# A change to a kernel

A Trainium2 kernel in raw Bass. Each change is traced through the code before it is run; then its result is given, and at the end why.

## The inputs

From the reference program:

~~~python
D_MODEL = 2048
BATCH = 1
SEQ = 256
DEPTH = 1
DEC_BATCH = 8
DEC_SEQ = 4
PAST_LEN = 1024
PAGE_SIZE = 128
HEAD_DIM = 64
MIX_A = D_MODEL // 2
H_A = MIX_A // HEAD_DIM
DIL_GROUPS = ((128, 1), (512, 4), (2048, 16))
WIN_MAX = 2048
N_BUCKETS = 32
MAX_DISTANCE = 2048
MIX_B = D_MODEL - MIX_A
H_B = 4
DV_B = MIX_B // H_B
DK_B = DV_B // 2
KEY_B = H_B * DK_B
GATE_RANK = 16
GATE_TAU = 16.0
GLA_CHUNK = 16
D_FF = ((8 * D_MODEL // 3 + 255) // 256) * 256
CONV_W = 3
EPS = 1e-6
ATTN_SCALE = HEAD_DIM ** -0.5
SPLIT_SIZES = (MIX_A, MIX_A, MIX_A, KEY_B, KEY_B, MIX_B, MIX_B, GATE_RANK)
IN_COLS = sum(SPLIT_SIZES)
kernel_name = 'hybrid_dilated_gla_convffn_step'
_drawn_inputs = setup_inputs
def setup_inputs(seed: int = 0) -> dict:
    key = jax.random.key(seed)
    ks = jax.random.split(key, 25)
    nrm = lambda i, shape, scale: scale * jax.random.normal(ks[i], shape, jnp.float32)
    gain = lambda i, shape: 1.0 + nrm(i, shape, 0.05)
    wbuf = min(WIN_MAX, PAST_LEN)
    return {
        'x_prompt': nrm(0, (BATCH, SEQ, D_MODEL), 1.0),
        'x_sample': nrm(1, (DEC_BATCH, DEC_SEQ, D_MODEL), 1.0),
        'cache_k_win': nrm(2, (DEPTH, DEC_BATCH, wbuf, H_A, HEAD_DIM), 1.0),
        'cache_v_win': nrm(3, (DEPTH, DEC_BATCH, wbuf, H_A, HEAD_DIM), 1.0),
        'state_gla': nrm(4, (DEPTH, DEC_BATCH, H_B, DK_B, DV_B), 1.0),
        'state_conv': nrm(5, (DEPTH, DEC_BATCH, CONV_W - 1, D_FF), 1.0),
        'c_prompt': nrm(6, (BATCH, D_MODEL), 1.0),
        'c_sample': nrm(7, (DEC_BATCH, D_MODEL), 1.0),
        'rel_bias': nrm(8, (N_BUCKETS, H_A), 0.5),
        'norm1_g': gain(9, (DEPTH, D_MODEL)),
        'norm2_g': gain(10, (DEPTH, D_MODEL)),
        'w_ada': nrm(11, (DEPTH, D_MODEL, 6 * D_MODEL), 0.5 * D_MODEL ** -0.5),
        'b_ada': nrm(12, (DEPTH, 6 * D_MODEL), 0.02),
        'w_in': nrm(13, (DEPTH, D_MODEL, IN_COLS), D_MODEL ** -0.5),
        'q_norm_g': gain(14, (DEPTH, HEAD_DIM)),
        'k_norm_g': gain(15, (DEPTH, HEAD_DIM)),
        'w_gate2': nrm(16, (DEPTH, GATE_RANK, KEY_B), GATE_RANK ** -0.5),
        'b_gate2': nrm(17, (DEPTH, KEY_B), 0.1),
        'a_out_g': gain(18, (DEPTH, HEAD_DIM)),
        'gla_out_g': gain(19, (DEPTH, DV_B)),
        'w_out': nrm(20, (DEPTH, D_MODEL, D_MODEL), D_MODEL ** -0.5),
        'w_up': nrm(21, (DEPTH, D_MODEL, 2 * D_FF), D_MODEL ** -0.5),
        'conv_w': nrm(22, (DEPTH, CONV_W, D_FF), CONV_W ** -0.5),
        'conv_b': nrm(23, (DEPTH, D_FF), 0.02),
        'w_down': nrm(24, (DEPTH, D_FF, D_MODEL), D_FF ** -0.5),
    }
def setup_inputs(seed=0):
    import zlib
    import numpy as np
    out = dict(_drawn_inputs(seed))
    spreads = {}
    factors = {'q_norm_g': 5.875, 'a_out_g': 5.344, 'gla_out_g': 8.0, 'conv_b': 27.297}
    for name, (base, spread) in spreads.items():
        noise = np.random.default_rng([zlib.crc32(name.encode()), seed]).standard_normal(out[name].shape)
        drawn = base * np.exp(spread * noise) if base else spread * noise
        out[name] = __import__('jax').numpy.asarray(drawn.astype(out[name].dtype))
    for name, factor in factors.items():
        out[name] = (out[name] * factor).astype(out[name].dtype)
    return out
~~~

## The kernel

This version passes the check below. Parts that the changes do not touch are left out, as marked.

~~~python
import math
from contextlib import ExitStack
import concourse.bass as bass
import numpy as np
from concourse import mybir
F32 = mybir.dt.float32
F32R = mybir.dt.float32r
ACT = mybir.ActivationFunctionType
ALU = mybir.AluOpType
AX_X = mybir.AxisListType.X
P = 128
D = 2048
SEQ = 256
NB, TS = 8, 4
NS = NB * TS
TOK = SEQ + NS
PAST = 1024
H_A, HD = 16, 64
PAIRS = H_A // 2
H_B, DK, DV = 4, 128, 256
RANK = 16
D_FF = 5632
EPS = 1e-6
TAU = 16.0
KD = D // P
# ... lines 26 to 52 left out
def constants():
    parts = []
    def add(name, a):
# ... lines 56 to 68 left out
    add("own_batch", np.tile((a[:, None] // TS == np.arange(NB)[None]).astype(np.float32), (P // NS, 1)))
# ... lines 70 to 72 left out
    add("mult_p", np.tile(multiplicity(dist), (H_A, 1)))
# ... lines 74 to 90 left out
    def step(self, name):
        assert self.names[self.at] == name, (self.names[self.at], name)
        self.at = (self.at + 1) % len(self.names)
        return self.sem, 1
    def upto(self, name, turn=0):
        return self.sem, (turn + 1) * len(self.names) + self.names.index(name) + 1
def build(nc, a, o, bias_rows, bias_full):
    ctx = ExitStack()
    with ctx:
# ... lines 100 to 109 left out
        xT = sb("xT", [P, KD, TOK])
# ... lines 111 to 116 left out
        con = sb("con", [P, keep])
# ... lines 118 to 134 left out
        kcT = sb("kcT", [P, 8, CK + NS])
        ps = ctx.enter_context(nc.psum_tensor("ps", [P, 8, 512], F32))
        def cview(name, rows=P):
            at, n = CONST_LAYOUT[name]
            return con[0:rows, at:at + n]
        ident, halves, ones = cview("ident"), cview("halves"), cview("ones")
        causal, causal_s, own_batch = cview("causal"), cview("causal_s", NS), cview("own_batch")
        sum_groups = cview("sum_groups")
        projf = proj[:, :, :].rearrange("p n c -> p (n c)")
        xr = projf[:, 0:3 * D].rearrange("p (t d) -> p t d", t=3)
        crow = projf[0:NC9, 6144:6144 + D]
        vrow = projf[:, 8192:8704].rearrange("p (t d) -> p t d", t=4)
        c0, cn = CONST_LAYOUT["hot_p"][0], CONST_LAYOUT["mult_s"]
        temp = projf[:, 8704:8704 + cn[0] + cn[1] - c0]
        def tview(name, rows):
            at, n = CONST_LAYOUT[name]
# ... lines 151 to 157 stand in the diff
        btab = work[0:H_A, 0:512]
        rs = work[:, 656:944]
        bias_s = work[:, 1248:2016]
        wglr = qkS[:, 0:256].rearrange("p (k c) -> p k c", k=KD)
        stat = work[:, 2016:2032]
        def scratch(lo, g, n):
            v = projf[:, lo:lo + g * n]
# ... lines 165 to 170 left out
        krows_s, vrows_s = projf[0:NS, pr0 + 2112:pr0 + 2240], work[0:NS, 1024:1152]
        bias_p = work[:, 0:1024].rearrange("p (j e c) -> p j e c", j=2, e=2)
        kv0 = 8 * TOK
        qd = projf[:, kv0:kv0 + 512]
        sc = projf[:, kv0 + 1856:kv0 + 2528]
        orow = projf[:, kv0 + 2528:kv0 + 3040]
        vrow_s = projf[0:NS, kv0 + 3296:kv0 + 4320]
        sT = work[:, 0:768].rearrange("p (t c) -> p t c", t=6)
        s0 = ring[:, :, 2048:2560].rearrange("p s (e v) -> p s e v", e=2)
# ... lines 180 to 229 left out
        x_in = [sem(f"x_half_in{n}") for n in range(2)]
# ... lines 231 to 233 left out
        btab_out, slant_out = sem("bias_table_out"), sem("bias_slant_out")
# ... lines 235 to 243 left out
        st = lambda name, *names: Steps(sem(name), *names)
        PT_ = st("prep_tensor", *(f"x{k}" for k in range(6)), "c", "x6", "x7", "vectors",
                 *(f"x{k}" for k in range(8, KD)), "bias_p", "bias_s")
        PV_ = st("prep_vector", *(f"x{k}" for k in range(6)), "c", "x6", "x7", "vectors",
# ... lines 248 to 257 stand in the diff
        NG = [st("norm1_groups", "m", "s", "r0", "r1", "r2", "r3"), st("norm2_groups", "m", "s", "t0", "t1", "t2", "t3")]
        NS_ = [st("norm1_scale", "scale"), st("norm2_scale", "scale")]
        NL = [st("norm1_lower", "l0", "l1", "l2", "l3"), st("norm2_lower", "l0", "l1", "l2", "l3")]
# ... lines 261 to 271 left out
        TV = st("pair_vector", "ms", "q", "k", "samples", "krows", "vrows", "biased",
                "max", "recip", "norm")
        TA = st("pair_scalar", "ln", "rs", "exp", "probT")
# ... lines 275 to 291 left out
        RA = st("gla_scalar", "abs", "exp", "ln", "eq", "eqs", "eks", "ekd", "ekds", "dec", "vrows",
# ... lines 293 to 333 left out
        UNITS = list(range(24, 40, 2))
# ... lines 335 to 389 left out
        def _(sp):
            def ada_load(s):
                i, at = s // 8, 512 * (s // 8) + D * (s // 4 % 2)
                place, slot, _ = ada_home(s)
# ... lines 394 to 399 left out
            def half_loads(w, columns, chunks, which=range(8)):
                for s in which:
                    sp.wait_ge(lo_done, chunks + 2 * s - 6)
                    half_load(w, s, columns[s // 2], s % SLOTS)
            def in_load(w):
                if w < 2:
                    sp.wait_ge(raw_used, w + 1)
                else:
                    sp.wait_ge(lo_done, CH_IN + 2 * w - 2)
# ... lines 409 to 415 left out
            def out_half(w):
                n, c = out_chunk(2 * w)
                if w >= 2:
                    sp.wait_ge(lo_done, CH_OUT + 2 * w - 2)
                half_load(w_out, c // 2, 256 * n, out_slab(w)[0])
            def gate_load(q):
                at = 5 * D + 512 * (q // 4)
                src = w_ada[:, 4 * (q % 4):4 * (q % 4) + 4, at:at + 512]
                spare, at, _ = gate_home(q)
                if spare:
                    if q >= 10:
                        sp.wait_ge(raw_used, RAW_OUT + q - 3)
                    sp.dma_start(gate_rows[:, at], src).then_inc(gate_in[at], 16)
                else:
                    if q >= 4:
                        sp.wait_ge(raw_used, RAW_OUT + q - 1)
                    sp.dma_start(slab(at, 4, 512), src).then_inc(full[at], 16)
            sp.dma_start(con[:, :], a["tables"][:, 0:keep]).then_inc(con_in, 16)
            for n in range(2):
                cols = slice(D // 2 * n, D // 2 * n + D // 2)
                sp.dma_start(xr[:, 0:2, cols], a["x_prompt"][0].rearrange("(t p) d -> p t d", p=P)[:, :, cols]
                             ).then_inc(x_in[n], 16)
                sp.dma_start(xr[0:NS, 2, cols], a["x_sample"].rearrange("b t d -> (b t) d")[:, cols]).then_inc(x_in[n], 16)
            for s in range(8):
                ada_load(s)
            in_load(0)
            in_load(1)
            for s in range(2):
# ... lines 444 to 451 stand in the diff
            sp.wait_ge(s0_out, 128)
            def cache_rows(g, u, half, values):
                cache = a["cache_v_win" if values else "cache_k_win"][0]
                batch = bass.ds(g * 2 + u // 2, 1)
# ... lines 456 to 458 left out
            def key_load(g, u):
                far, near = cache_rows(g, u, 1 - u % 2, False)
                sp.dma_start(slab(u, KT, 512)[:, 0, :], far).then_inc(far_in[u], 16)
                sp.dma_start(slab(u, KT, 512)[:, 1:KT, :], near).then_inc(full[u], 16)
            def key_loads(g, us):
                for u in us:
                    sp.wait_ge(*ST.upto(f"k{8 * (1 - u % 2) + 5 + u // 2 * 2}", g - 1))
                    key_load(g, u)
            def first_keys():
                for u in (1, 3):
                    sp.wait_ge(raw_used, RAW_OUT - 1 + u // 2)
                    key_load(0, u)
                for u in (0, 2):
                    sp.wait_ge(lo_done, CH_OUT - 2 + u)
# ... lines 473 to 475 left out
            def value_loads(g, near_tiles=KT - 1):
                sp.wait_ge(*SO.upto("v", g - 1))
                for u in range(4):
                    far, near = cache_rows(g, u, u % 2, True)
                    sp.dma_start(values_view(u)[:, 0, :], far).then_inc(vals_in[u], 16)
                    sp.dma_start(values_view(u)[:, 1:1 + near_tiles, :], near[:, 0:near_tiles]).then_inc(vals_in[u], 16)
            def last_value_loads():
                for u in range(4):
                    near = cache_rows(NB // 2 - 1, u, u % 2, True)[1]
                    sp.dma_start(values_view(u)[:, 3:KT, :], near[:, 2:KT - 1]).then_inc(last_vals_in, 16)
            first_keys()
            sp.wait_ge(used, CH_OUT + BUFS)
# ... lines 488 to 496 left out
            sp.wait_ge(*ST.upto("k15", 3))
# ... lines 498 to 504 left out
            sp.wait_ge(*OV.upto("gla_lo"))
# ... lines 506 to 510 left out
            for s in (0, 2):
                sp.wait_ge(lo_done, CH_UP - 2 + s)
                half_load(w_up, s, columns[s // 2], s)
            for s in (1, 3):
                sp.wait_ge(raw_used, RAW_OUT + 5 + s // 2)
# ... lines 516 to 525 left out
            with sp.Fori(0, 4) as i:
                for s in range(8):
                    kg, h = s // 2, s % 2
                    sp.wait_ge(lo_done, i * 24 + (CH_DOWN + 6 * kg + 3 * h - 6))
# ... lines 530 to 533 left out
        def _(pool):
# ... lines 535 to 551 left out
            pool.wait_ge(*PV_.upto("bias_p"))
            pool.dma_start(bias_rows[:, :], btab).then_inc(btab_out, 16)
            pool.wait_ge(btab_out, 16)
            pool.wait_ge(*AT.upto("turn_b", 2))
# ... lines 556 to 569 stand in the diff
                pool.dma_start(o["new_gla_p"][h], stp).then_inc(stp_out, 16)
                pool.wait_ge(*RV.upto("state1", h))
# ... lines 572 to 577 stand in the diff
                    p = i * 2 + j
                    if j == 0:
                        pool.wait_ge(*TQ.upto("squares", i * 2))
# ... lines 581 to 583 left out
                    pool.dma_start(bias_p[:, j], by_head[:, bass.ds(p * 2, 2), :]).then_inc(biasp_in[j], 16)
                    pool.wait_ge(*TV.upto("krows", p))
                    pool.sem_inc(pool_turns, 1)
                    cols = bass.ds(p * P, P)
# ... lines 588 to 605 left out
            def history(j, i):
                pool.dma_start(hrow[:, j], hist[:, bass.ds(i * 512, 512)]).then_inc(hist_in[j], 16)
            def conv_rows(i):
                pool.wait_ge(*FA.upto("rows", i))
                pool.sem_inc(pool_turns, 1)
                pool.dma_start(o["new_conv_p"][:, bass.ds(i * 512, 512)], crows[0:2]).then_inc(conv_out, 16)
                pool.dma_start(o["new_conv_s"][:, bass.ds(i * 512, 512)], crows[2:18]).then_inc(conv_out, 16)
# ... lines 613 to 631 left out
        def _(pe):
            mm, turn = nc.tensor.matmul, nc.tensor.transpose
            for s_ in (PT_, *NT, AT, BT, GT, TS_, TT, ST, SO, RT, OT, FT, DT):
# ... lines 635 to 642 stand in the diff
                    last = turn(ps[:, 4, NC9 * k:NC9 * k + NC9], crow[:, P * k:P * k + P], ident[0:NC9, 0:NC9])
                last.then_inc(*PT_.step("c"))
            def vectors():
                pe.wait_ge(vec_in, 16 * 15)
                pe.wait_ge(*PV_.upto("c"))
                for t, (n, c) in enumerate(((128, 0), (88, 128), (88, 216), (9, 304))):
                    last = turn(ps[:, 4, c:c + n], vrow[0:n, t, :], ident[0:n, 0:n])
                last.then_inc(*PT_.step("vectors"))
            def x_turns(k):
                if k in (0, 8):
                    pe.wait_ge(x_in[k // 8], 32)
                if k >= 3:
                    pe.wait_ge(*PV_.upto(f"x{k - 3}"))
                for t in range(3):
                    n = P if t < 2 else NS
                    last = turn(ps[:, k % 3, P * t:P * t + n], xr[0:n, t, P * k:P * k + P], ident[0:n, 0:n])
                last.then_inc(*PT_.step(f"x{k}"))
            def biases():
                pe.wait_ge(temp_in, 32)
                pe.wait_ge(rel_in, 64)
                pe.wait_ge(*PV_.upto("x15"))
                mm(ps[0:H_A, 0, :], relb[0:NBUCK, :], tview("hot_p", NBUCK), start=True,
                   stop=True).then_inc(*PT_.step("bias_p"))
                pe.wait_ge(*PV_.upto("rel_rows"))
# ... lines 667 to 680 stand in the diff
                    last = mm(ps[:, 4, 0:TOK], ones, sq2[n % 2][:, k, :], start=(n + k == 0), stop=(n + k == 8))
                last.then_inc(*NT[1].step(f"s{n}"))
            def ada_slab(bank, s, rows):
                for k in range(4):
                    last = mm(ps[32 * k:32 * k + 32, bank, :], c32[:, 4 * (s % 4) + k, :], rows[:, k, :],
                              start=(s % 4 == 0), stop=(s % 4 == 3))
                last.then_inc(raw_used, 1)
            def ada_turn(bank):
                pe.sem_inc(row_turns, 1)
                for n in range(4):
                    last = mm(ps[:, bank, NC9 * n:NC9 * n + NC9], mrow[:, P * n:P * n + P], sum_groups, start=True, stop=True)
                return last
            def early_slab(s):
                i, half = s // 8, s // 4 % 2
                if i and s % 4 == 0:
                    pe.wait_ge(*AA.upto("rows_b" if half else "rows_a", i - 1))
                place, slot, landed = ada_home(s)
                pe.wait_ge((full, first_in, lead_in)[place][slot], landed)
                ada_slab(7 if half else 3, s, slab(slot, 4, 512) if place == 0 else (first_rows, lead_rows)[place - 1][slot])
            def early_turn(i, half):
                pe.wait_ge(*AA.upto("rows_b" if half else "rows_a", i))
# ... lines 702 to 729 stand in the diff
                return mm(out, w_lo, x_hi, start=False, stop=stop)
            def late_ada(r):
                G = r // 4
# ... lines 733 to 815 left out
            def head(h, r):
                if r == 0:
                    pe.wait_ge(*GA.upto("rows"))
                    pe.wait_ge(wg2_in, 16)
                    mm(ps[:, 7, 0:TOK], wg2[:, P * h:P * h + P], glrT, start=True, stop=True).then_inc(*RT.step("z"))
# ... lines 821 to 832 left out
                if r == 4:
                    pe.wait_ge(*RV.upto("ki0", h))
                    mm(ps[0:NS, 7, 384:384 + NS], ke, qe_own, start=True, stop=True).then_inc(*RT.step("att_s"))
# ... lines 836 to 842 left out
                if r == 5:
# ... lines 844 to 848 left out
                    mm(ps[:, 4, 0:DV], kdr[:, 1, :], vbr[:, 1, :], start=False, stop=True).then_inc(*RT.step("state"))
# ... lines 850 to 873 left out
                if r == 8:
                    pe.wait_ge(*RA.upto("sq", h))
# ... lines 876 to 878 left out
                    last.then_inc(*RT.step("sum"))
            def pair(p, r):
                if r == 0:
                    pe.wait_ge(*TQ.upto("squares", p))
                    pe.wait_ge(*RN.upto("o1", H_B - 1))
# ... lines 884 to 903 left out
                if r == 4:
                    pe.wait_ge(*TV.upto("norm", p))
# ... lines 906 to 909 left out
                if r == 5:
                    pe.wait_ge(*TA.upto("probT", p))
                    if p + 1 < PAIRS:
                        pe.wait_ge(*TV.upto("ms", p + 1))
# ... lines 914 to 917 left out
            pe.wait_ge(*PV_.upto("bias_s"))
            pe.wait_ge(*NM[0].upto("ms"))
# ... lines 920 to 969 left out
            def probabilities(g):
                pe.wait_ge(*SV.upto("norm", g))
# ... lines 972 to 974 left out
                turn(ps[0:NS, 7, P:2 * P], sc[:, CK:CK + NS], ident).then_inc(*SO.step("probT"))
# ... lines 976 to 1019 left out
            def head_sums(n):
                pe.wait_ge(*OA.upto(f"sq{n}"))
# ... lines 1022 to 1062 left out
            pe.wait_ge(*NM[1].upto("ms"))
# ... lines 1064 to 1126 left out
        def _(act):
            f = nc.scalar.activation
            for r, name in ((slice(0, 1), "c_prompt"), (slice(1, NC9), "c_sample")):
                act.dma_start(crow[r, :], a[name]).then_inc(c_in, 16)
            for s_ in (PA_, *NA, *NH, CA, AA, BS, GA, TA, SA, SK[0], RA, RS, OA, FA, DA):
# ... lines 1132 to 1152 stand in the diff
                    act.wait_ge(*NG[0].upto(f"r{k}", j))
                    f(hhi[:, t, :], hraw[:, t, :], ACT.Copy).then_inc(*NH[0].step(f"h{k}"))
            def norm2_hi(j):
# ... lines 1156 to 1187 left out
            def spent(i, chunks, j):
                act.wait_ge(used, i * 16 + (chunks + BUFS + j))
            def ada_rows(i, half):
# ... lines 1191 to 1200 stand in the diff
            for j in range(1, 4):
                in_hi(j)
            def lead_load(a):
                place, slot, _ = ada_home(8 + a)
                dst = slab(slot, 4, 512) if place == 0 else lead_rows[slot]
                at = 512 * (1 + a // 8) + D * (a // 4 % 2)
# ... lines 1207 to 1209 left out
            def late_load(r):
                at, slot = 2 * D + 512 * (r // 4), late_slab(r)[0]
# ... lines 1212 to 1214 left out
            def early_copy(j):
                act.wait_ge(used, CH_IN + BUFS + j + 1)
                act.wait_ge(*PV_.upto("bias_s"))
                f(proj[:, UNITS[j % 8], :], ps[:, early_banks(j)[0], 0:TOK], ACT.Copy).then_inc(tile_a, 1)
            def tile_copy(n):
                act.wait_ge(used, CH_IN + BUFS + 4 * n + 4)
                if n == R0:
                    act.wait_ge(*RN.upto("o1", H_B - 1))
# ... lines 1223 to 1231 left out
            def head(h, r):
# ... lines 1233 to 1238 left out
                if r == 1:
# ... lines 1240 to 1242 left out
                    f(ex, ex, ACT.Exp, scale=-1.0).then_inc(*RA.step("exp"))
                    act.wait_ge(*RA.upto("exp", h))
                    f(ex, ex, ACT.Ln, bias=1.0).then_inc(*RA.step("ln"))
                if r == 3:
                    act.wait_ge(*RV.upto("dd", h))
                    f(qp, qp, ACT.Exp, scale=1 / TAU).then_inc(*RA.step("eq"))
                    f(qe, cums, ACT.Exp, scale=1 / TAU).then_inc(*RA.step("eqs"))
                    f(ke, cums, ACT.Exp, scale=-1 / TAU).then_inc(*RA.step("eks"))
                    f(kd[:, 0:SEQ], cum, ACT.Exp, scale=-1 / TAU, bias=rb[:, 8:9]).then_inc(*RA.step("ekd"))
                    f(kd[:, SEQ:TOK], kd[:, SEQ:TOK], ACT.Exp, scale=1 / TAU).then_inc(*RA.step("ekds"))
                    f(dec, cums.rearrange("p (b t) -> p b t", t=TS)[:, :, TS - 1], ACT.Exp,
                      scale=1 / TAU).then_inc(*RA.step("dec"))
# ... lines 1255 to 1257 left out
                    f(vbr[0:NS, 2, :], ps[0:NS, 6, 0:256], ACT.Copy).then_inc(*RA.step("vrows"))
# ... lines 1259 to 1271 left out
                if r == 7:
# ... lines 1273 to 1275 left out
                    last.then_inc(*RA.step("sq"))
                if r == 9:
                    act.wait_ge(*RN.upto("ms", h))
                    f(rso, rso, ACT.Ln).then_inc(*RA.step("lnr"))
                    act.wait_ge(*RA.upto("lnr", h))
                    f(rso, rso, ACT.Exp, scale=-0.5).then_inc(*RA.step("rs"))
            def pair(p, r):
                if r == 1:
                    act.wait_ge(*TV.upto("ms", p))
                    f(rsqk, rsqk, ACT.Ln).then_inc(*TA.step("ln"))
                    act.wait_ge(*TA.upto("ln", p))
                    f(rsqk, rsqk, ACT.Exp, scale=-0.5).then_inc(*TA.step("rs"))
# ... lines 1288 to 1336 left out
            def softmax(g):
                act.wait_ge(*SV.upto("max", g))
                f(sc, sc, ACT.Exp, bias=stat[:, 0:1], accum_out=stat[:, 1:2]).then_inc(*SA.step("exp"))
            def probabilities(g):
# ... lines 1341 to 1344 left out
                f(sT[0:NS, 5, :], ps[0:NS, 7, P:2 * P], ACT.Copy).then_inc(*SA.step("probT"))
# ... lines 1346 to 1370 left out
            for n in range(2):
                f(proj[:, 8 + 4 * n:12 + 4 * n, :], proj[:, 4 * n:4 * n + 4, :], ACT.Square).then_inc(*OA.step(f"sq{n}"))
# ... lines 1373 to 1375 left out
            for n in range(2):
                m = proj[:, 8 + 4 * n:12 + 4 * n, :]
                act.wait_ge(*OV.upto(f"ms{n}"))
                f(m, m, ACT.Ln).then_inc(*OA.step(f"ln{n}"))
            for n in range(2):
                m = proj[:, 8 + 4 * n:12 + 4 * n, :]
                act.wait_ge(*OA.upto(f"ln{n}"))
                f(m, m, ACT.Exp, scale=-0.5).then_inc(*OA.step(f"rs{n}"))
# ... lines 1384 to 1387 left out
            for j in range(5, 32 + LEAD):
                if j < 32:
                    hi_of(out_slab, CH_OUT, j)
                else:
                    hi(0, j - 32, SL_UP, CH_UP)
                if j in (9, 11, *range(15, 32, 4)):
# ... lines 1394 to 1400 stand in the diff
            for j in range(LEAD, 4):
                hi(0, j, SL_UP, CH_UP)
            for j in range(2, 4):
# ... lines 1404 to 1456 left out
            def out_rows(i):
                for t in range(3):
# ... lines 1459 to 1463 left out
                    m = P if t < 2 else NS
# ... lines 1465 to 1479 left out
        def _(dve):
            v = nc.vector
# ... lines 1482 to 1487 stand in the diff
                v.tensor_copy(xT[:, k, :], ps[:, k % 3, 0:TOK]).then_inc(*PV_.step(f"x{k}"))
            def rel_copies():
                v.memset(rel_rows, 0.0).then_inc(*PV_.step("zero_rel"))
                dve.wait_ge(*PV_.upto("zero_rel"))
# ... lines 1492 to 1499 left out
                last.then_inc(*PV_.step("rel_rows"))
            def biases():
                dve.wait_ge(*PT_.upto("bias_p"))
                v.tensor_tensor(btab, ps[0:H_A, 0, :], tview("mult_p", H_A), ALU.add).then_inc(*PV_.step("bias_p"))
                dve.wait_ge(*PT_.upto("bias_s"))
                ms = tview("mult_s", P)
                v.tensor_tensor(bias_s[:, 0:512], ps[:, 1, :], ms[:, 0:512], ALU.add)
                v.tensor_tensor(bias_s[:, 512:CK], ps[:, 2, 0:P], ms[:, 512:CK], ALU.add).then_inc(*PV_.step("bias_s0"))
                new = ps[:, 2, P:P + NS].rearrange("p (a c) -> p a c", a=1).to_broadcast([P, 4, NS])
                v.tensor_tensor(bias_s[:, CK:].rearrange("p (g c) -> p g c", g=4), new,
                                ms[:, CK:].rearrange("p (g c) -> p g c", g=4), ALU.add).then_inc(*PV_.step("bias_s"))
# ... lines 1511 to 1520 left out
            def late_mod(G):
# ... lines 1522 to 1525 left out
                v.tensor_tensor(modT[:, t:t + 4, :], src, bias.to_broadcast([P, 4, NC9]),
                                ALU.add).then_inc(*BV.step(f"mod{G % 2}"))
            def spent(i, chunks, j):
                dve.wait_ge(used, i * 16 + (chunks + BUFS + j))
            def mod(i):
                for t in (4 * i, KD + 4 * i):
                    src = ps[:, 5 + t // KD, 0:4 * NC9].rearrange("p (n c) -> p n c", n=4)
# ... lines 1533 to 1541 stand in the diff
                scale = modT[:, scl + k0:scl + k0 + m, :]
                v.scalar_tensor_tensor(out=scale, in0=scale, scalar=1.0, in1=gain, op0=ALU.add,
# ... lines 1544 to 1550 stand in the diff
                return hraw[:, k0:k0 + n, SEQ:TOK].rearrange("p k (b t) -> p k b t", t=TS)
            def by_batch(t, n):
                return modT[:, t:t + n, 1:NC9].rearrange("p k (b a) -> p k b a", a=1).to_broadcast([P, n, NB, TS])
            def norm2_scaled(n):
                if n == 0:
                    dve.wait_ge(*NS_[1].upto("scale"))
                dve.wait_ge(*UV.upto(f"u{n % 4}", n // 4))
                for k in (2 * n, 2 * n + 1):
                    v.tensor_scalar(hraw[:, k, 0:SEQ], xT[:, k, 0:SEQ], modT[:, 4 * KD + k, 0:1], None, ALU.mult)
                xs = xT[:, 2 * n:2 * n + 2, SEQ:TOK].rearrange("p k (b t) -> p k b t", t=TS)
                v.tensor_tensor(samples(2 * n, 2), xs, by_batch(4 * KD + 2 * n, 2), ALU.mult).then_inc(*NX.step(f"x{n}"))
            def norm2_samples(j):
                r = rs[:, SEQ:TOK].rearrange("p (a c) -> p a c", a=1).to_broadcast([P, 4, NS])
                hs = hraw[:, 4 * j:4 * j + 4, SEQ:TOK]
                v.tensor_tensor(hs, hs, r, ALU.mult).then_inc(*NG[1].step("m"))
            def norm2_shift(j):
                dve.wait_ge(*NG[1].upto("m", j))
                v.tensor_tensor(samples(4 * j, 4), samples(4 * j, 4), by_batch(3 * KD + 4 * j, 4),
                                ALU.add).then_inc(*NG[1].step("s"))
            def norm2_root(j, k):
                h = hraw[:, 4 * j + k, 0:SEQ]
                v.tensor_tensor(h, h, rs[:, 0:SEQ], ALU.mult).then_inc(*NG[1].step(f"t{k}"))
# ... lines 1573 to 1582 left out
            def norm_group(j):
# ... lines 1584 to 1586 left out
                dve.wait_ge(*NS_[0].upto("scale", j))
# ... lines 1588 to 1590 left out
                v.tensor_tensor(samples(4 * j, 4), samples(4 * j, 4), by_batch(4 * j, 4),
                                ALU.add).then_inc(*NG[0].step("s"))
                for k in range(4):
                    t = 4 * j + k
                    h = hraw[:, t, 0:SEQ]
                    v.tensor_scalar(h, h, modT[:, KD + t, 0:1], modT[:, t, 0:1], ALU.mult,
                                    ALU.add).then_inc(*NG[0].step(f"r{k}"))
# ... lines 1598 to 1610 left out
            for k in range(KD):
                x_copy(k)
                if k == 5:
                    dve.wait_ge(*PT_.upto("c"))
                    v.tensor_copy(c32[:, :, 0:NC9], ps[:, 4, 0:KD * NC9].rearrange("p (k c) -> p k c", k=KD)
                                  ).then_inc(*PV_.step("c"))
                if k == 7:
# ... lines 1618 to 1624 stand in the diff
            mod(0)
            norm_group(0)
            in_lo(0)
# ... lines 1628 to 1632 left out
            def early_copy(j):
                dve.wait_ge(used, CH_IN + BUFS + j + 1)
                for t in range(2):
                    tile, bank = UNITS[j % 8] + t, early_banks(j)[t]
                    if j < 8:
                        if t:
                            v.tensor_copy(proj[:, tile, :], ps[:, bank, 0:TOK]).then_inc(tile_v, 1)
                    else:
                        dve.wait_ge(tile_v if t else tile_a, j - 7)
                        v.tensor_tensor(proj[:, tile, :], ps[:, bank, 0:TOK], proj[:, tile, :],
                                        ALU.add).then_inc(tile_v if t else tile_a, 1)
# ... lines 1644 to 1656 left out
            def head(h, r):
# ... lines 1658 to 1666 left out
                if r == 1:
                    dve.wait_ge(*RT.upto("z", h))
                    v.tensor_scalar(zb, ps[:, 7, 0:TOK], small[:, BG + h:BG + h + 1], None,
                                    ALU.add).then_inc(*RV.step("z"))
                if r == 2:
                    dve.wait_ge(*RA.upto("ln", h))
# ... lines 1673 to 1676 left out
                    v.tensor_tensor_scan(cum, keep_g, ex, 0.0, ALU.mult, ALU.add).then_inc(*RV.step("cum"))
# ... lines 1678 to 1717 left out
                if r == 6:
                    dve.wait_ge(*RT.upto("att7", h))
                    v.tensor_tensor(attT, ps[:, 7, 0:384], causal, ALU.mult).then_inc(*RV.step("att"))
                    v.tensor_tensor(attS, ps[0:NS, 7, 384:384 + NS], causal_s, ALU.mult).then_inc(*RV.step("att_s"))
# ... lines 1722 to 1737 left out
                if r == 9:
                    dve.wait_ge(*RT.upto("sum", h))
                    v.tensor_scalar(rso, ps[:, 4, 0:TOK], 1 / DV, EPS, ALU.mult, ALU.add).then_inc(*RN.step("ms"))
                if r == 10:
                    dve.wait_ge(*RA.upto("rs", h))
# ... lines 1743 to 1752 left out
            def pair(p, r):
# ... lines 1754 to 1759 left out
                if r == 1:
                    dve.wait_ge(*TS_.upto("sums", p))
                    v.tensor_scalar(rsqk, ps[:, 4:6, 0:TOK], 1 / HD, EPS, ALU.mult, ALU.add).then_inc(*TV.step("ms"))
                if r == 2:
                    dve.wait_ge(*TA.upto("rs", p))
# ... lines 1765 to 1773 left out
                if r == 3:
                    dve.wait_ge(*TT.upto("kv_rows", p))
                    for g, (dst, dst_s, name) in enumerate(((krows, krows_s, "krows"), (vrows, vrows_s, "vrows"))):
                        dve.wait_ge(kv_stored, p + 1)
                        v.tensor_copy(dst, ps[:, 6 + g, 0:256].rearrange("p (t c) -> p t c", t=2))
                        v.tensor_copy(dst_s, ps[0:NS, 6 + g, 256:384]).then_inc(*TV.step(name))
# ... lines 1780 to 1795 left out
                if r == 4:
# ... lines 1797 to 1804 left out
                    last.then_inc(*TV.step("norm"))
# ... lines 1806 to 1837 left out
            dve.wait_ge(*PV_.upto("bias_s"))
# ... lines 1839 to 1869 left out
            def norm_scores(g):
# ... lines 1871 to 1873 left out
                v.tensor_scalar(sc, sc, stat[:, 2:3], None, ALU.mult).then_inc(*SV.step("norm"))
# ... lines 1875 to 1899 left out
            def head_means(n):
                dve.wait_ge(*OT.upto(f"sums{n}"))
                v.tensor_scalar(proj[:, 8 + 4 * n:12 + 4 * n, :], ps[:, 4:8, 0:TOK], 1 / HD, EPS, ALU.mult,
                                ALU.add).then_inc(*OV.step(f"ms{n}"))
# ... lines 1904 to 1913 left out
            for n in range(2):
                k = slice(4 * n, 4 * n + 4)
                dve.wait_ge(*OA.upto(f"rs{n}"))
# ... lines 1917 to 1925 left out
            def gated(gate, tile, psum, out, steps, n, i):
# ... lines 1927 to 1931 left out
                for m in range(2):
                    v.scalar_tensor_tensor(
# ... lines 1934 to 1936 left out
                        op0=ALU.mult, op1=ALU.add)
                dve.wait_ge(*steps.upto(f"s{n}", i))
                for m in range(2):
                    last = v.tensor_tensor(out(m)[:, SEQ:TOK], tmp[:, NS * m:NS * m + NS],
                                           xT[:, bass.ds(tile + m, 1), SEQ:TOK].rearrange("p a c -> p (a c)"), ALU.add)
                last.then_inc(*steps.step(f"u{n}"))
            def out_tiles(n):
# ... lines 1944 to 1946 left out
                gated(2 * KD, t, ps[:, 2 * (n % 2):2 * (n % 2) + 2, :],
                      lambda m, t=t: xT[:, t + m, :], UV, n % 4, n // 4)
            for j in range(5, 32 + LEAD):
# ... lines 1950 to 1953 left out
                if j in (9, 11) or j >= 13 and j % 4 == 1:
                    n = (j - 9) // 2 if j < 13 else (j - 5) // 4
                    out_tiles(n)
# ... lines 1957 to 1963 stand in the diff
                norm2_samples(j)
                if j:
                    norm2_lo(j - 1, 3)
# ... lines 1967 to 1976 left out
            v.memset(gpad[:, :, 0:2], 0.0).then_inc(*FZ.step("zero"))
            dve.wait_ge(*FZ.upto("zero"))
# ... lines 1979 to 2080 left out
def kernel(**inputs):
# ... lines 2082 to 2092 left out
    bias_rows = nc.dram_tensor("bias_rows", [H_A, 512], F32)
    bias_full = nc.dram_tensor("bias_full", [H_A, P, SEQ], F32)
# ... lines 2095 to 2102 left out
~~~

## The check

Each version is built for the chip and then run in the instruction-level simulator with its race detector on. The run must end, and the outputs must be finite and agree with the reference within bounds. A version can fail by a data race, a semaphore race, a deadlock, NaN or inf, wrong values, a read of memory that it has not written, or a refusal by the build. The simulator fills memory that was never written with NaN and refuses most reads of bytes that still belong to an earlier tile.

## Change 1, to the kernel above

~~~diff
--- before.py
+++ after.py
@@ -151,7 +151,9 @@
             return temp[0:rows, at - c0:at - c0 + n]
         relb = projf[:, 11300:11316]
         rel_rows = projf[:, 11328:11456]
-        sq = projf[:, 11520:13824].rearrange("p (j n c) -> p j n c", j=2, n=4)
+        x_squares = projf[:, 11520:12544]
+        diag = projf[:, 12544:12928].rearrange("p (t c) -> p t c", t=3)
+        x_sums, roots = projf[:, 12928:12934], projf[:, 12936:12939]
         sq2 = [work[:, t:t + 2 * TOK].rearrange("p (n c) -> p n c", n=2) for t in (0, 944)]
         lead_rows = [projf[:, t:t + 2048].rearrange("p (k c) -> p k c", k=4) for t in (KD * TOK, 40 * TOK)]
         hraw = projf[:, 0:KD * TOK].rearrange("p (n c) -> p n c", n=KD)
@@ -248,10 +250,10 @@
                  *(f"x{k}" for k in range(8, KD)), "zero_rel", "rel_rows", "bias_p",
                  "bias_s0", "bias_s")
         PA_ = st("prep_scalar", "silu_c")
-        NT = [st("norm1_tensor", "s0", "s1", "s2", "s3"), st("norm2_tensor", *(f"s{n}" for n in range(8)))]
-        NA = [st("norm1_scalar", "q0", "q1", "q2", "q3", "ln", "rs"),
+        NT = [st("norm1_tensor", "roots"), st("norm2_tensor", *(f"s{n}" for n in range(8)))]
+        NA = [st("norm1_scalar", *(f"q{n}" for n in range(6)), "ln", "rs"),
               st("norm2_scalar", *(f"q{n}" for n in range(8)), "ln", "rs")]
-        NM = [st(f"norm{n}_mean", "ms") for n in (1, 2)]
+        NM = [st("norm1_mean", "zero", "sum", "ms", "diag", "rs"), st("norm2_mean", "ms")]
         NX = st("norm2_scaled", *(f"x{n}" for n in range(8)))
         NP = st("norm1_rooted", *(f"t{j}" for j in range(4)))
         NH = [st("norm1_upper", "h0", "h1", "h2", "h3"), st("norm2_upper", "hs", "h0", "h1", "h2", "h3")]
@@ -444,8 +446,10 @@
                 sp.wait_ge(raw_used, s + 3)
                 ada_load(s + 8)
             sp.wait_ge(*PT_.upto("x15"))
+            sp.wait_ge(*NA[0].upto("q5"))
             ada_load(10)
-            sp.wait_ge(*NT[0].upto("s3"))
+            sp.wait_ge(*NT[0].upto("roots"))
+            sp.wait_ge(*NM[0].upto("diag"))
             ada_load(11)
             for w in range(2, 48):
                 in_load(w)
@@ -556,14 +560,15 @@
             pool.dma_start(wglr, w_in[:, :, 6144:6160]).then_inc(wglr_in, 16)
             pool.wait_ge(*CV.upto("glr_lo"))
             pool.dma_start(wg2, a["w_gate2"][0]).then_inc(wg2_in, 16)
-            slant = bass.AP(bias_rows[:, :].tensor, P - 1, [[512, H_A], [-1, P], [1, SEQ]])
-            pool.dma_start(bias_full[:, :, :], slant).then_inc(slant_out, 16)
-            pool.wait_ge(slant_out, 16)
+            def slant(h):
+                rows = bass.AP(bias_rows[:, :].tensor, 512 * 4 * h + P - 1, [[512, 4], [-1, P], [1, SEQ]])
+                pool.dma_start(bias_full[4 * h:4 * h + 4, :, :], rows).then_inc(slant_out, 16)
             s_in = a["state_gla"][0].rearrange("(s e) h k v -> k h e s v", e=2)
             s_out = o["new_gla_s"].rearrange("(s e) h k v -> k h e s v", e=2)
             for h in range(H_B):
                 if h:
                     pool.wait_ge(s0_out, 32 * h)
+                slant(h)
                 for e in range(2):
                     pool.dma_start(s0[:, :, e, :], s_in[:, h, e]).then_inc(s0_in, 16)
                 pool.wait_ge(*RA.upto("stp", h))
@@ -572,6 +577,7 @@
                 for e in range(2):
                     pool.dma_start(s_out[:, h, e], s0[:, :, e, :]).then_inc(s0_out, 16)
             pool.wait_ge(*RN.upto("o1", H_B - 1))
+            pool.wait_ge(slant_out, 16 * H_B)
             by_head = bias_full[:, :, :].rearrange("h p c -> p h c")
             with pool.Fori(0, PAIRS // 2) as i:
                 for j in range(2):
@@ -635,8 +641,6 @@
                 pe.sem_inc(s_.sem, len(s_.names))
             pe.sem_inc(used, BUFS)
             pe.wait_ge(con_in, 16)
-            for n in range(6):
-                mm(ps[:, 7, 0:256], ident, con[:, 0:256], start=True, stop=True)
             def condition_turns():
                 pe.wait_ge(*PA_.upto("silu_c"))
                 for k in range(KD):
@@ -667,14 +671,16 @@
                 mm(ps[:, 1, :], rel_rows, tview("hot_s", P)[:, 0:512], start=True, stop=True)
                 mm(ps[:, 2, 0:160], rel_rows, tview("hot_s", P)[:, 512:672], start=True,
                    stop=True).then_inc(*PT_.step("bias_s"))
-            def norm_sum(j):
-                pe.wait_ge(*NA[0].upto(f"q{j}"))
-                if j == 0:
-                    pe.wait_ge(*PV_.upto("vectors"))
-                for k in range(4):
-                    last = mm(ps[:, 4, 0:TOK], ones, sq[:, j % 2, k, :], start=(j + k == 0),
-                              stop=(j == 3 and k == 3))
-                last.then_inc(*NT[0].step(f"s{j}"))
+            def norm_roots():
+                pe.wait_ge(*NM[0].upto("diag"))
+                pe.wait_ge(*PV_.upto("vectors"))
+                for t in range(3):
+                    n = P if t < 2 else NS
+                    last = mm(ps[:, 4, P * t:P * t + n], ones[0:n, :], diag[0:n, t, 0:n], start=True, stop=True)
+                last.then_inc(*NT[0].step("roots"))
+            def idle_products(n):
+                for _ in range(n):
+                    mm(ps[:, 6, 0:256], ident, con[:, 0:256], start=True, stop=True)
             def norm2_sum(n):
                 pe.wait_ge(*NA[1].upto(f"q{n}"))
                 for k in range(2):
@@ -702,28 +708,27 @@
                 if half == 0:
                     pe.wait_ge(*AV.upto("mod", i - 1))
                 ada_turn(6 if half else 5).then_inc(*AT.step("turn_b" if half else "turn_a"))
+            idle_products(5)
             for k in range(8):
                 x_turns(k)
+                idle_products(1)
                 if k == 5:
                     condition_turns()
             vectors()
             for k in range(8, KD):
                 x_turns(k)
-            early_slab(0)
-            early_slab(1)
-            norm_sum(0)
-            early_slab(2)
-            norm_sum(1)
-            early_slab(3)
-            norm_sum(2)
+                idle_products(1)
+            for s in range(4):
+                early_slab(s)
+            norm_roots()
             early_slab(4)
-            norm_sum(3)
-            early_slab(5)
             biases()
             early_turn(0, 0)
-            early_slab(6)
-            early_slab(7)
+            for s in range(5, 8):
+                early_slab(s)
             early_turn(0, 1)
+            for _ in range(8):
+                mm(ps[:, 2, 0:256], ident, con[:, 0:256], start=True, stop=True)
             def three(out, w_hi, w_lo, x_hi, x_lo, start, stop):
                 mm(out, w_hi, x_hi, start=start, stop=False)
                 mm(out, w_hi, x_lo, start=False, stop=False)
@@ -1132,21 +1137,26 @@
                 act.sem_inc(s_.sem, len(s_.names))
             act.wait_ge(c_in, 32)
             f(crow, crow, ACT.Silu).then_inc(*PA_.step("silu_c"))
-            def norm_square(j):
-                act.wait_ge(*PV_.upto(f"x{4 * j + 3}"))
-                if j >= 2:
-                    act.wait_ge(*NT[0].upto(f"s{j - 2}"))
-                f(sq[:, j % 2], xT[:, 4 * j:4 * j + 4, :], ACT.Square).then_inc(*NA[0].step(f"q{j}"))
+            def norm_squares():
+                act.wait_ge(*NM[0].upto("zero"))
+                for n in range(2):
+                    act.wait_ge(x_in[n], 32)
+                    for t in range(3):
+                        m, q = P if t < 2 else NS, 3 * n + t
+                        if q:
+                            act.wait_ge(*NA[0].upto(f"q{q - 1}"))
+                        f(x_squares[0:m], xr[0:m, t, D // 2 * n:D // 2 * n + D // 2], ACT.Square,
+                          accum_out=x_sums[0:m, 2 * t + n:2 * t + n + 1]).then_inc(*NA[0].step(f"q{q}"))
             def norm2_square(n):
                 act.wait_ge(*UV.upto(f"u{n % 4}", n // 4))
                 if n >= 2:
                     act.wait_ge(*NT[1].upto(f"s{n - 2}"))
                 f(sq2[n % 2], xT[:, 2 * n:2 * n + 2, :], ACT.Square).then_inc(*NA[1].step(f"q{n}"))
-            def norm_root(n):
+            def root(n, r):
                 act.wait_ge(*NM[n].upto("ms"))
-                f(rs, rs, ACT.Ln).then_inc(*NA[n].step("ln"))
+                f(r, r, ACT.Ln).then_inc(*NA[n].step("ln"))
                 act.wait_ge(*NA[n].upto("ln"))
-                f(rs, rs, ACT.Exp, scale=-0.5).then_inc(*NA[n].step("rs"))
+                f(r, r, ACT.Exp, scale=-0.5).then_inc(*NA[n].step("rs"))
             def norm_hi(j):
                 for k in range(4):
                     t = 4 * j + k
@@ -1191,10 +1201,9 @@
                 act.wait_ge(raw_used, 8 * i + 4 * half + 4)
                 act.wait_ge(*AT.upto("turn_a" if half else "turn_b", i - 1 + half))
                 f(mrow[:, :], ps[:, 7 if half else 3, :], ACT.Copy).then_inc(*AA.step("rows_b" if half else "rows_a"))
-            for j in range(4):
-                norm_square(j)
+            norm_squares()
+            root(0, roots)
             ada_rows(0, 0)
-            norm_root(0)
             ada_rows(0, 1)
             in_hi(0)
             norm_hi(0)
@@ -1394,7 +1403,7 @@
                     norm2_square((j - 9) // 2 if j < 15 else (j - 7) // 4)
             norm2_square(7)
             act.wait_ge(stp_out, 64)
-            norm_root(1)
+            root(1, rs)
             late_rows(13)
             for j in range(2):
                 norm2_hi(j)
@@ -1482,6 +1491,7 @@
             for s_ in (PV_, *NM, *NG, *NS_, NP, *NL, CV, AV, BV, TQ, TV, TO, SQ, SV, SK[1], RV, RN, RG, OV, UV, NX, FV, FZ, DV_):
                 dve.sem_inc(s_.sem, len(s_.names))
             v.memset(c32[:, :, :], 0.0).then_inc(fill_c, 1)
+            v.memset(x_sums, 0.0).then_inc(*NM[0].step("zero"))
             dve.wait_ge(fill_c, 1)
             def x_copy(k):
                 dve.wait_ge(*PT_.upto(f"x{k}"))
@@ -1533,9 +1543,21 @@
                     bias = small[:, t + BA:t + BA + 4].rearrange("p (n a) -> p n a", a=1)
                     last = v.tensor_tensor(modT[:, t:t + 4, :], src, bias.to_broadcast([P, 4, NC9]), ALU.add)
                 last.then_inc(*AV.step("mod"))
-            def norm_mean(n, bank):
-                dve.wait_ge(*NT[n].upto("s7" if n else "s3"))
-                v.tensor_scalar(rs, ps[:, bank, 0:TOK], 1 / D, EPS, ALU.mult, ALU.add).then_inc(*NM[n].step("ms"))
+            def norm_roots():
+                dve.wait_ge(*NA[0].upto("q5"))
+                halves_of = x_sums.rearrange("p (t n) -> p t n", n=2)
+                v.tensor_tensor(roots, halves_of[:, :, 0], halves_of[:, :, 1], ALU.add).then_inc(*NM[0].step("sum"))
+                dve.wait_ge(*NM[0].upto("sum"))
+                v.tensor_scalar(roots, roots, 1 / D, EPS, ALU.mult, ALU.add).then_inc(*NM[0].step("ms"))
+                dve.wait_ge(*NA[0].upto("rs"))
+                for t in range(3):
+                    last = v.tensor_scalar(diag[:, t, :], ident, roots[:, t:t + 1], None, ALU.mult)
+                last.then_inc(*NM[0].step("diag"))
+                dve.wait_ge(*NT[0].upto("roots"))
+                v.tensor_copy(rs, ps[:, 4, 0:TOK]).then_inc(*NM[0].step("rs"))
+            def norm2_mean():
+                dve.wait_ge(*NT[1].upto("s7"))
+                v.tensor_scalar(rs, ps[:, 4, 0:TOK], 1 / D, EPS, ALU.mult, ALU.add).then_inc(*NM[1].step("ms"))
             def norm_scale(n, k0, m):
                 scl, g = (KD, N1) if n == 0 else (4 * KD, N2)
                 gain = small[:, g + k0:g + k0 + m].rearrange("p (k a) -> p k a", a=1).to_broadcast([P, m, NC9])
@@ -1544,7 +1566,7 @@
                                        op1=ALU.mult).then_inc(*NS_[n].step("scale"))
             def norm_rooted(j):
                 r = rs.rearrange("p (a c) -> p a c", a=1).to_broadcast([P, 4, TOK])
-                dve.wait_ge(*NA[0].upto("rs"))
+                dve.wait_ge(*NM[0].upto("rs"))
                 v.tensor_tensor(hraw[:, 4 * j:4 * j + 4, :], xT[:, 4 * j:4 * j + 4, :], r,
                                 ALU.mult).then_inc(*NP.step(f"t{j}"))
             def samples(k0, n):
@@ -1618,7 +1640,7 @@
                     dve.wait_ge(*PT_.upto("vectors"))
                     v.tensor_copy(small[:, :], ps[:, 4, 0:313]).then_inc(*PV_.step("vectors"))
             rel_copies()
-            norm_mean(0, 4)
+            norm_roots()
             biases()
             norm_rooted(0)
             dve.wait_ge(*AT.upto("turn_b", 0))
@@ -1957,7 +1979,7 @@
                     norm2_scaled(n)
                 if j == 13:
                     late_mod(12)
-            norm_mean(1, 4)
+            norm2_mean()
             dve.wait_ge(*NX.upto("x7"))
             dve.wait_ge(*NA[1].upto("rs"))
             for j in range(4):
~~~

### Trace

1. Hunks in order.
- Views: `sq` (projf 11520:13824) becomes `x_squares` 11520:12544, `diag` 12544:12928, `x_sums` 12928:12934, `roots` 12936:12939.
- Steps: NT[0] has one name, NA[0] has q0..q5, ln, rs, and NM[0] has zero, sum, ms, diag, rs.
- SP: `ada_load(10)` also waits q5; `ada_load(11)` waits roots and diag.
- Pool: the slant DMA becomes four DMAs on `slant_out`, one per head turn, with a wait for 64 later.
- PE: warm-up products leave bank 7; `norm_roots` writes bank 4; `idle_products` writes bank 6; slabs are reordered; eight products write bank 2 after `early_turn(0, 1)`.
- ACT: squares of `xr` with `accum_out`; `root(n, r)`; `root(0, roots)` now precedes `ada_rows(0, 0)`.
- DVE: memset of `x_sums`, `norm_roots`, `norm2_mean`; `norm_rooted` waits NM[0] rs.

2. Views. The last new column is 12939, inside the old 13824. `diag` is 3*128 = 384 columns, matching 12544:12928. Does anything live on top? `lead_rows[1]` starts at 40*288 = 11520 and ends at 13568, so it covers all four views; `lead_rows[0]` is 4608:6656, over the tail of `xr` (0:6144) and over `crow`. The home function is left out, but the SP waits show loads 10 and 11 guarding these. Load 10 waits x15 (PE reads of `xr`) and q5 (ACT reads). Load 11 waits roots (the PE read of `diag`) and diag (the last DVE read of `roots`, itself after q5 and after the ACT root). Those reads are covered.

3. `hraw` 0:4608 overlaps `xr`. Can `norm_rooted(0)` overwrite x while ACT still squares it? It waits NM[0] rs, which DVE issues after waiting q5, and PE's x15 turns precede the roots matmuls. Closed.

4. Arithmetic and unwritten bytes. For q = 3n+t, ACT writes column 2t+n, so the six columns are distinct; `halves_of[:, :, 0]` plus `[:, :, 1]` is the full row sum over 2048. For t=2 only 32 rows are written. Are the rest NaN? `v.memset(x_sums, 0.0)` fills all rows and ACT waits "zero". Rows 32..127 then become EPS and a finite root of 1000. The matmul takes `diag[0:n, t, 0:n]`, so they are not used. `ones.T @ diag` places root c in column c on every partition, giving columns 0:128, 128:256 and 256:288. `rs` receives what Ln then Exp(-0.5) formerly gave. Values hold.

5. DVE order inside `norm_roots`: q5, sum, ms, ACT's ln and rs, diag, NT[0] roots, copy. Each same-engine read of `roots` is separated by a semaphore: "sum" is waited before the scale, and ACT's rs before the diag. The step names come in the order zero, sum, ms, diag, rs, so the assertion holds. ACT waits each previous q before reusing `x_squares`.

6. Deadlock? PE does slabs 0..3, then waits diag. DVE needs the x copies, the vectors, its relative rows and q5; ACT needs x_in, c_in and zero. None of the printed waits points at slab 4 or later. SP's raw_used 3 and 4 are met by slabs 0..3. ACT's `root` waits ms and precedes `ada_rows(0, 0)`, which needs raw_used 4. `early_turn(0, 0)` needs rows_a, which ACT produces after its root. No cycle.

7. Bank 4. PE's later `pe.wait_ge(*NM[0].upto("ms"))` used to mean that DVE had read bank 4; "ms" now comes before the `rs` copy from bank 4. Does bank 4 lose its guard? PE first waits `PV_.upto("bias_s")`, issued by DVE after the rs copy. The Trainium skill describes the Vector queue as strict FIFO, which does not by itself state completion order; the bias_s wait sits behind the copy on that queue. This is at most a weak point. Before the roots matmuls, PE waits `PV_.upto("vectors")`, covering the earlier bank 4 reader.

8. Bank 6 idle products. They all precede `early_turn(0, 1)` on PE, and the DVE reader `mod(0)` waits turn_b. TensorE completes matmuls in program order per the Trainium skill's page TensorE: Matmul & The Clock Gate. Closed. The operands `ident` and `con[:, 0:256]` are covered by `con_in`, and each has `start=True`.

9. Pool. For h = 0..3 the offset is 2048h + 127, with rows of 512 and -p + c between -127 and 255: in bounds. Four increments of 16 reach 64 and the only printed wait is 64, before `by_head` is read, so no partial count is used. `btab_out` 16 was waited before bias_rows is read.

10. Bank 2 products: `mm(ps[:, 2, 0:256], ident, con[:, 0:256], ...)`, eight times after `early_turn(0, 1)`. Who else touches bank 2? PE's `biases()` writes `ps[:, 2, 0:160]` and increments PT bias_s. DVE's `biases()` then waits PT bias_s and reads `ps[:, 2, 0:P]` for bias_s0 and `ps[:, 2, P:P + NS]` for bias_s. Both reads lie inside columns 0:256. Is PE held until they finish?

11. PE's path from `biases()` to those products is as follows.
- `early_turn(0, 0)` waits AA rows_a and AV mod of turn -1. The latter is met by the initial `sem_inc`.
- Slabs 5..7 have i = 0, so no AA wait, only the landed loads, which SP issued up front.
- `early_turn(0, 1)` waits AA rows_b. ACT issues rows_b after raw_used 8 and AT turn_a 0.
- ACT's only earlier DVE waits are NM[0] zero and ms, both before DVE's `biases()`.
No chain therefore includes bias_s0 or bias_s.

12. Is a wait placed before the products in some other form? The PE wait `pe.wait_ge(*PV_.upto("bias_s"))` exists, but comes after the `pair` definition; the products sit before `def three`, hence earlier in the stream. The previous program reached that wait before touching bank 2 again. DVE meanwhile has to finish the rs copy, the bias_p add and a 512-column add before its bank 2 reads. Slabs 5..7 probably give it time, but time is not an order. The Trainium skill's PSUM page asks for semaphores per bank and quadrant, as a TensorE write beside a VectorE read is a collision. If the write lands first, bias_s also takes constants in place of biases.

13. Weighing. The norm rewrite closes on values, memory reuse and progress. The bank 4 point is weak. The certain fault is the missing order between the eight PE writes of bank 2 and the two DVE reads there, independent of schedule as an ordering matter. With a race detector on, a data race on PSUM bank 2 is the expected first failure; wrong values would need a late DVE and rank lower.

Verdict before the run: it fails with a data race (chance of passing: 6 in 100).

### Result

The version failed with a data race.

~~~text
PsumBankConflict: PSUM bank conflict (core 0): PE WRITE(ps) and the earlier DVE READ(ps) both use PSUM bank 2, partitions 0-31, and nothing orders them: the earlier instruction is DVE instruction #47 and engine PE is only synchronized with DVE instructions through #42.
Prior Instruction I-15872 : DVE TensorTensor out=[dt.float32@work_set+1888:[[2048, 128], [1, 128]]] in=[dt.float32@ps_set+1152:[[4096, 128], [0, 4], [1, 32]], dt.float32@proj_set+11040:[[13824, 128], [1, 128]]] op=AluOpType.add  update:S[prep_vector]++1
Current Instruction I-1019 :  PE Matmult out=[dt.float32@ps_set+1024:[[4096, 128], [1, 256]]] in=[dt.float32@con_set:[[817, 128], [1, 256]], dt.float32@con_set:[[817, 128], [1, 128]]] start_tensor_calc=True stop_tensor_calc=True tile_size=(128, 128) tile_position=(0, 0) 
~~~

## Trying a fix

Steps 10 to 12 found this fault. The PE write of `ps` at +1024 is an eight-product `mm`; DVE #47, reading at +1152, is the `bias_s` add. Counting back, #42 is the last `diag` product. PE needs `bias_s` before the products.

~~~diff
--- before.py
+++ after.py
@@ -728,4 +728,5 @@
                 early_slab(s)
             early_turn(0, 1)
+            pe.wait_ge(*PV_.upto("bias_s"))
             for _ in range(8):
                 mm(ps[:, 2, 0:256], ident, con[:, 0:256], start=True, stop=True)
~~~

The wait puts all the products behind DVE #47 and, on the same queue, the other bias reads and the `rs` copy from bank 4. DVE reaches `bias_s` before it waits for `turn_b`, and PE has already issued the `bias_s` product, so no cycle arises. It is the last `prep_vector` step, so no later increment can race. What remains is a fault in left-out lines that the early stop hid, which weighs little. Chance of passing: 88 in 100.

The patched version passed the check.

The run confirms that a PE wait on `bias_s` ahead of the eight products clears the bank 2 conflict without a deadlock; the patched version was not run on a chip. The patch cures the fault and keeps the whole change. It gives up any overlap of these products with DVE's bias adds. The same order would hold with the products right after the existing `pe.wait_ge(*PV_.upto("bias_s"))`; that placement was not run.

## Why change 1 failed

The deciding rule is in the Trainium skill's PSUM page: two engines on one bank and quadrant need an order, whichever columns they touch. In the earlier passing kernel no printed PE line between `biases()` and its wait on `bias_s` writes bank 2, so that wait was enough.

On a chip an overlap raises `PSUM_COLLISION` and spoils the read, and an earlier write replaces the bias scores with constants. How often that would happen is not run.

The trace in hindsight. The forecast before the first run was right, and steps 10 to 12 decided it. The message names the `bias_s` read; the `bias_s0` read, one DVE instruction earlier, is unordered by the same code but was not reported. The patched version keeps the new norm path, so in the simulator its pass settles step 7's bank 4 doubt, along with the views, the step counts and the split slant DMAs. Step 2 rested partly on the left-out `ada_home`.

To carry over. When filler matmuls are added to keep TensorE busy, list every other engine's reads and writes of the chosen PSUM bank in the quadrants that the filler writes. For each, find a wait or a chain of waits that orders it with the filler: PE must be held behind the accesses that come before, and the accesses that come after must be held behind the filler.
